# A change to a kernel

A Trainium2 kernel in raw Bass. Each change is traced through the code before it is run; then its result is given, and at the end why.

## The inputs

From the reference program:

~~~python
D_MODEL = 1024
BATCH = 1
SEQ = 256
DEPTH = 2
GRID_W = 64
CTX_LEN = 256
M_HEADS = 4
M_DQK = 128
M_DV = 256
M_CHUNK = 64
M_QK = M_HEADS * M_DQK
M_V = M_HEADS * M_DV
M_GATES = 2 * 2 * M_HEADS
A_HEADS = 8
A_KV_HEADS = 2
A_GROUP = A_HEADS // A_KV_HEADS
A_HD = 128
A_Q = A_HEADS * A_HD
A_KV = A_KV_HEADS * A_HD
Q_BLOCK = 128
ROPE_THETA = 10000.0
C_WIDTH = D_MODEL
CONV_K = 3
D_FF = 4 * D_MODEL
N_MOD = 6
EPS = 1e-6
COL_SIZES = (M_QK, M_QK, M_V, M_V, M_GATES, A_Q, A_KV, A_KV, C_WIDTH, C_WIDTH, C_WIDTH, D_MODEL, D_MODEL, D_MODEL)
IN_COLS = sum(COL_SIZES)
kernel_name = 'hybrid_mlstm_gqa_shortconv_prefix_block'
_drawn_inputs = setup_inputs
def setup_inputs(seed: int = 0) -> dict:
    key = jax.random.key(seed)
    ks = jax.random.split(key, 24)
    nrm = jax.random.normal
    f32 = jnp.float32
    ib = 0.1 * nrm(ks[8], (DEPTH, 2, 1, M_HEADS), f32)
    fb = 3.0 + jnp.linspace(0.0, 3.0, M_HEADS, dtype=f32)[None, None, None, :] + 0.1 * nrm(ks[9], (DEPTH, 2, 1, M_HEADS), f32)
    return {
        'x': nrm(ks[0], (BATCH, SEQ, D_MODEL), f32),
        'c': nrm(ks[1], (BATCH, D_MODEL), f32),
        'ctx': nrm(ks[2], (BATCH, CTX_LEN, D_MODEL), f32),
        'c_ctx': nrm(ks[3], (D_MODEL,), f32),
        'w_ada': nrm(ks[4], (DEPTH, D_MODEL, N_MOD * D_MODEL), f32) * (0.5 * D_MODEL ** -0.5),
        'b_ada': 0.02 * nrm(ks[5], (DEPTH, N_MOD * D_MODEL), f32),
        'norm1': 1.0 + 0.05 * nrm(ks[6], (DEPTH, D_MODEL), f32),
        'norm2': 1.0 + 0.05 * nrm(ks[7], (DEPTH, D_MODEL), f32),
        'w_in': nrm(ks[10], (DEPTH, D_MODEL, IN_COLS), f32) * D_MODEL ** -0.5,
        'mlstm_gate_b': jnp.concatenate([ib, fb], axis=2),
        'mlstm_norm': 1.0 + 0.05 * nrm(ks[11], (DEPTH, M_V), f32),
        'q_norm': 1.0 + 0.05 * nrm(ks[12], (DEPTH, A_HD), f32),
        'k_norm': 1.0 + 0.05 * nrm(ks[13], (DEPTH, A_HD), f32),
        'conv_w': nrm(ks[14], (DEPTH, CONV_K, C_WIDTH), f32) * CONV_K ** -0.5,
        'w_proj_m': nrm(ks[15], (DEPTH, M_V, D_MODEL), f32) * M_V ** -0.5,
        'w_proj_a': nrm(ks[16], (DEPTH, A_Q, D_MODEL), f32) * A_Q ** -0.5,
        'w_proj_c': nrm(ks[17], (DEPTH, C_WIDTH, D_MODEL), f32) * C_WIDTH ** -0.5,
        'w_out': nrm(ks[18], (DEPTH, D_MODEL, D_MODEL), f32) * D_MODEL ** -0.5,
        'w_up': nrm(ks[19], (DEPTH, D_MODEL, D_FF), f32) * D_MODEL ** -0.5,
        'w_down': nrm(ks[20], (DEPTH, D_FF, D_MODEL), f32) * D_FF ** -0.5,
        'final_norm': 1.0 + 0.05 * nrm(ks[21], (D_MODEL,), f32),
    }
def setup_inputs(seed=0):
    import zlib
    import numpy as np
    out = dict(_drawn_inputs(seed))
    spreads = {}
    factors = {'mlstm_norm': 8.0, 'q_norm': 8.0, 'k_norm': 8.0}
    for name, (base, spread) in spreads.items():
        noise = np.random.default_rng([zlib.crc32(name.encode()), seed]).standard_normal(out[name].shape)
        drawn = base * np.exp(spread * noise) if base else spread * noise
        out[name] = __import__('jax').numpy.asarray(drawn.astype(out[name].dtype))
    for name, factor in factors.items():
        out[name] = (out[name] * factor).astype(out[name].dtype)
    return out
~~~

## The kernel

This version passes the check below. Parts that the changes do not touch are left out, as marked.

~~~python
from contextlib import ExitStack
import numpy as np
import concourse.bass as bass
from concourse import mybir
F32 = mybir.dt.float32
F32R = mybir.dt.float32r
ALU = mybir.AluOpType
ACT = mybir.ActivationFunctionType
AX = mybir.AxisListType.X
P = 128
D = 1024
KT = D // P
DEPTH = 2
# ... lines 14 to 16 left out
TT = TOK // P
GRID_W = 64
MH, MQK, MV = 4, 128, 256
AH, AKV, AHD = 8, 2, 128
CONV_K = 3
FF = 4 * D
PC = 256
NB = PC // P
NC = D // PC
EPS = 1e-6
ROPE_THETA = 10000.0
ADAS = DEPTH * 6 * NC
RAW = 4
# ... lines 30 to 36 stand in the diff
for _n, _s in SIZES.items():
    COL[_n] = _at
# ... lines 39 to 107 left out
EPW = 1280
def spans_tt(l):
# ... lines 110 to 123 stand in the diff
             for g, group in enumerate(groups) if group["kind"] == "sum" for j in range(2)]
    for n, q in enumerate(pairs):
        q["home"] = "W" if n < FIRST_PAIRS or n % 2 else "G"
    assert len(pieces) == len(homes) and len(pieces) + 2 * len(pairs) == ADAS
    return groups, pieces, pairs
FIRST_PAIRS = 6
ADA_GROUPS, ADA, PAIRS = make_ada()
FILL_N2 = [2 * NC, 4 * NC]
FILL_N1 = 3 * NC
def make_plan():
    plan = []
    count = dict(panel=0, ada=0)
# ... lines 136 to 139 left out
    def panel(kind, l, c, b=0, k="panel"):
        plan.append(dict(k=k, kind=kind, l=l, c=c, b=b))
# ... lines 142 to 144 left out
    def step(k, l, **kw):
        plan.append(dict(k=k, l=l, **kw))
# ... lines 147 to 149 left out
    def row_turn(at, g):
# ... lines 151 to 154 left out
        for wait, k in ((1, "adarow"), (2, "adaturn"), (2, "modulation")):
            later(at + wait, k, g=g)
    def ada(n=1):
        for _ in range(n):
            a = count["ada"]
# ... lines 160 to 166 stand in the diff
        each = KT // len(sums) + (KT % len(sums) > 0)
        for i, at in enumerate(sums):
            later(at, "weighted", n=n, kts=(i * each, min(KT, (i + 1) * each)))
# ... lines 170 to 178 stand in the diff
    def head(kind, l, c, b=0):
        part(kind, l, c, b, 0, KH)
    def heads(l, n):
        step("heads", l, kind="mk" if n == 1 else "up", b=0)
    def spread_apply(l, n, fill=0):
        step("spread", l, n=n)
        ada(fill)
        for j in range(NC):
            step("apply", l, n=n, j=j)
        heads(l, n)
    for l in range(DEPTH):
        more = l < DEPTH - 1
        if l == 0:
# ... lines 192 to 218 stand in the diff
        step("gate_w", l)
        panel("mk", l, 0)
        panel("mk", l, 1)
# ... lines 222 to 349 left out
    for st in plan:
# ... lines 351 to 354 left out
    for i, st in enumerate(plan):
# ... lines 356 to 363 left out
    def use(st, name, bank):
        st["u"][name] = (bank, uses[bank])
        uses[bank] += 1
    start = dict(k="start", l=0, u={})
    use(start, "par2", 3)
    for st in plan:
        k = st["k"]
        if k == "mean":
            use(st, "ss", 3)
# ... lines 373 to 379 stand in the diff
                use(st, tt, 2 * tt)
# ... lines 381 to 395 left out
        elif k == "turn_x":
            for kt in range(KT // 2):
                use(st, kt, (0, 3)[kt % 2])
        elif k == "turn_params":
# ... lines 400 to 406 stand in the diff
                st["u"] = group_use[st["g"], "sum"]
        elif k == "adasum":
            if PAIRS[st["n"]]["j"] == 0:
                use(st, 0, (2, 1)[st["g"] % 2])
                group_use[st["g"], "sum"] = st["u"]
            else:
                st["u"] = group_use[st["g"], "sum"]
# ... lines 414 to 427 left out
        elif k == "weigh":
            whole = st["l"] < DEPTH - 1
# ... lines 430 to 452 left out
        elif k in ("scores", "probs"):
# ... lines 454 to 458 left out
PLAN, NPANELS = make_plan()
PANELS = [st for st in PLAN if st["k"] == "panel"]
def panel_no(kind, l, c, b=0):
    return next(st["p"] for st in PANELS if (st["kind"], st["l"], st["c"], st["b"]) == (kind, l, c, b))
def trunk(nc, x, c, ctx_in, c_ctx, w_ada, b_ada, norm1, norm2, w_in, gate_b, mnorm, qnorm, knorm, conv_w,
          w_pm, w_pa, w_pc, w_out, w_up, w_down, fnorm, consts, out):
    ctx = ExitStack()
    with ctx:
# ... lines 467 to 475 left out
        raw = at("raw", [P, RAW, KT, PC], F32, o); o += RAW * KT * PC * 4
        wL = at("wL", [P, RAW, KT, PC], F32R, o - RAW * KT * PC * 4)
        wH = at("wH", [P, HIGH, KT, PC], F32R, o); o += HIGH * KT * PC * 4
# ... lines 479 to 491 left out
        G = o
        merged = at("merged", [P, KT, TOK], F32, o); o += K16
        panel_bytes = KT * PC * 4
        T = G + K16
# ... lines 496 to 501 left out
        x_in = at("x_in", [P, TT, D], F32, G)
# ... lines 503 to 525 left out
        n_sq = at("n_sq", [P, 2, 2, TOK], F32, T)
# ... lines 527 to 540 left out
        mean_d, mean_h, eps = (small[:, i:i + 1] for i in range(3))
        eps_h = small[:, 12:13]
        n_sd, n_rs = small[:, 4:8], small[:, 8:12]
        f_ss, f_b = small[:, 16:24], small[:, 24:28]
        q_sd, q_rs = small[:, 16:24], small[:, 24:32]
        pars = [at(f"pars{i}", [P, P if i < 2 else 16], F32, o + 512 * i) for i in range(3)]; o += 1120
        A = o
        ada_rows = at("ada_rows", [P, 2, PC], F32, o); o += NB * TOK * 4
        modT = at("modT", [P, 2, 48, 2], F32, o); o += 768
# ... lines 550 to 555 left out
        gain = at("gain", [P, KT, 2], F32, o); o += 64
# ... lines 557 to 567 left out
        def sem(name):
            return ctx.enter_context(nc.semaphore(name))
        s_small = sem("small_loaded")
        s_par_rows = sem("param_rows_loaded")
        s_x = [sem(f"x_loaded{i}") for i in range(2)]
# ... lines 573 to 578 left out
        s_tables = sem("tables_loaded")
        ada_done = sem("ada_piece_done")
        s_raw = [sem(f"raw_loaded{i}") for i in range(RAW)]
        s_out = sem("out_stored")
        wH_ready = sem("weights_high_ready")
        wL_ready = sem("weights_rest_ready")
# ... lines 585 to 587 left out
        free = [sem(f"bank_free{i}") for i in range(4)]
        s_const = sem("constants_ready")
        s_silu = sem("silu_ready")
        s_cexp = sem("c_exp_ready")
        c_zeroed = sem("c_wide_zeroed")
        s_par = sem("params_ready")
# ... lines 594 to 599 stand in the diff
        gn_ready = sem("natural_gate_ready")
        ft_ready = sem("final_x_ready")
# ... lines 602 to 612 left out
        wL0_ready = sem("first_weights_rest_ready")
# ... lines 614 to 617 left out
        hf_ready = sem("h_float_ready")
        nt_ready = sem("normed_x_ready")
        hc_ready = sem("h_high_context_ready")
        hH_ready = sem("h_high_ready")
# ... lines 622 to 701 left out
        same_home = {a: [b for b in range(a) if ADA[b]["home"] == ADA[a]["home"]] for a in range(len(ADA))}
        same_pair = {n: [q for q in range(n) if PAIRS[q]["home"] == PAIRS[n]["home"]] for n in range(len(PAIRS))}
        pair_bank = {st["n"]: st["u"][0] for st in PLAN if st["k"] == "adasum"}
# ... lines 705 to 717 stand in the diff
        x_no = {}
        for st in PLAN:
# ... lines 720 to 737 left out
        def x_needed(st):
            l, n, j = st["l"], st["n"], st["j"]
            if n == 2:
                return x_no[l, "wo", 0, j] + 1
            return x_no[l - 1, "down", FF // D - 1, j] + 1
# ... lines 743 to 748 left out
        def norm_halves(st):
            return [(slice(CTX, TOK), 0)] + ([(slice(0, CTX), 1)] if norm_cols(st).start == 0 else [])
# ... lines 751 to 766 left out
        def bank(eng, u, what=None):
            b, n = u
            eng.wait_ge(full[b], n + 1)
            return pc[:, b, :]
        dchain = sem("vector_chain")
        def norm_cols(st):
            only_latent = st["l"] == DEPTH or (st["l"] == DEPTH - 1 and st["n"] == 2)
            return slice(CTX, TOK) if only_latent else slice(0, TOK)
        block = ctx.enter_context(nc.Block())
        @block.sync
        def _(sp):
# ... lines 778 to 807 left out
            def load_panel(p):
                to = raw[:, p % RAW, :, :]
                sp.dma_start(wide(to) if halved(PANELS[p]) else to, panel_source(PANELS[p])).then_inc(s_raw[p % RAW], 16)
            sp.dma_start(con[:, 0:FIRST_COLS], consts[:, 0:FIRST_COLS]).then_inc(s_small, 16)
            sp.dma_start(par_rows[2][0:8, :], c.rearrange("a (r q) -> (a r) q", q=P)).then_inc(s_small, 16)
# ... lines 813 to 824 stand in the diff
                    l = st["l"]
# ... lines 826 to 856 left out
        def _(pe):
# ... lines 858 to 905 left out
            def run_values(st):
# ... lines 907 to 909 left out
                for tt in range(TT):
# ... lines 911 to 914 left out
                    for k_ in range(KH):
# ... lines 916 to 918 left out
                        first, end = kt == 0, kt == KT - 1
# ... lines 920 to 925 left out
            def run_panel(st, kts=slice(0, KT)):
# ... lines 927 to 934 left out
                if p >= 2 and kts.start == 0:
# ... lines 936 to 946 stand in the diff
                    split_ready(0)
                    split_ready(KH)
                    for tt in range(TT):
                        dst = pp[:, slot, tt // 2, (tt % 2) * PC:(tt % 2 + 1) * PC]
                        ts_ = slice(tt * P, (tt + 1) * P)
                        for kt in range(KT):
                            pe.matmul(dst, hi[:, kt, ts_], wH[:, hs_, kt, :], start=kt == 0, stop=False)
# ... lines 954 to 959 left out
                for kt in range(KT)[kts]:
# ... lines 961 to 964 left out
                    first, end = kt == 0, kt == KT - 1
# ... lines 966 to 981 left out
            n_norm = 0
            for st in PLAN:
# ... lines 984 to 993 left out
                elif k == "turn_x":
                    half = st["half"]
# ... lines 996 to 1012 left out
                elif k == "mean":
                    b = claim(u["ss"])
# ... lines 1015 to 1021 stand in the diff
                    for tt in range(norm_cols(st).start // P, TT):
                        last = pe.matmul(b[:, tt:tt + 1], n_sum[:, tt * P:(tt + 1) * P], mean_d, start=True, stop=True)
# ... lines 1024 to 1030 stand in the diff
                    filled(last, u["rs"])
                elif k == "turn_nat":
                    half = st["half"]
                    pe.wait_ge(x_ready, x_no[l, "wo", 0, 2 * half + 1] + 1)
# ... lines 1035 to 1040 left out
                elif k == "gate_nat":
                    for i in range(2):
                        b = claim(u[i])
                        for c in range(2):
                            r = 2 * (2 * i + c)
                            last = pe.matmul(b[:, c * PC:(c + 1) * PC], row_sum[:, r:r + 1].to_broadcast([P, P]),
# ... lines 1047 to 1053 stand in the diff
                        pe.wait_ge(s_silu, 1)
                    pe.wait_ge(s_ada[home], 16 * (len(same_home[a]) + 1))
                    at_ = C_AT - 2 * i
                    for step_ in range(2):
# ... lines 1058 to 1066 stand in the diff
                elif k == "adasum":
                    n, j = st["n"], PAIRS[st["n"]]["j"]
# ... lines 1069 to 1248 left out
        def _(act):
# ... lines 1250 to 1259 left out
            n_norm = n_hf = 0
# ... lines 1261 to 1267 left out
            for st in PLAN:
                k, l, u = st["k"], st["l"], st["u"]
                if k == "start":
                    act.wait_ge(s_par, 2)
                    act.activation(c2e[:, :, :], c2[:, :, :], ACT.Exp, scale=-1.0).then_inc(s_cexp, 1)
                elif k == "first_split":
                    split(PANELS[st["p"]])
                elif k == "first_rest":
                    act.wait_ge(s_tables, 16)
                    act.activation(one_row[:, :], con[:, CONST_COLS - 16:CONST_COLS - 8], ACT.Copy).then_inc(one_row_ready, 1)
                elif k == "turn_x":
                    half = st["half"]
                    for kp in range(0, KT // 2, 2):
# ... lines 1281 to 1286 stand in the diff
                        split(nx)
                    kind, p, c_, b_ = st["kind"], st["p"], st["c"], st["b"]
                    slot = p % 2
                    ts_ = slice(0, TOK) if kind in ("mk", "ak") else cols(l)
                    src = pp[:, slot, :, ts_]
                    if kind in ("mk", "mq"):
                        act.wait_ge(panel_done, p + 1)
                        w = 1 if kind == "mk" else 0
                        act.activation(qk[:, 2 * c_:2 * c_ + 2, w, ts_], src, ACT.Copy,
                                       scale=1.0 if w else float(MQK) ** -0.5).then_inc(mqk_ready, 1)
                        act.wait_ge(mqk_ready, 4 * l + (c_ + 1 if w else 3 + c_))
                        act.sem_inc(slot_free[slot], 1)
                    elif kind == "mo":
                        act.wait_ge(panel_done, p + 1)
                        act.activation(sig_o[:, c_ % 2, :, ts_], src, ACT.Tanh, scale=0.5).then_inc(so_exp, 1)
                        act.wait_ge(so_exp, l * MH + c_ + 1)
                        act.sem_inc(slot_free[slot], 1)
                    elif kind in ("ak", "aq"):
# ... lines 1305 to 1309 left out
                        if j:
                            bk, un = next(q for q in PLAN if q["k"] == "qss" and q["l"] == l and q["j"] == j - 1)["u"][0]
# ... lines 1312 to 1332 left out
                    elif kind == "cu":
# ... lines 1334 to 1337 left out
                        for b in range(NB):
                            wt = pars[l][:, ROW_CONV + 2 * c_ + b:ROW_CONV + 2 * c_ + b + 1]
                            act.activation(c_acc[:, b, sg, :], c_u[:, b, sg, 0:LAT], ACT.Copy, scale=wt).then_inc(c1_ready, 1)
                    elif kind == "cb":
                        y_high(y_no[l, "c", c_], y_tmp[:, :, ts_], slice(2 * c_, 2 * c_ + 2), ts_)
                    elif kind == "up":
# ... lines 1344 to 1348 left out
                        act.sem_inc(slot_free[slot], 1)
# ... lines 1350 to 1359 stand in the diff
                        act.wait_ge(x_ready, x_needed(st))
                    if j == 0 and n_norm:
                        act.wait_ge(sq_used, 5 * n_norm)
                    elif j == 1 and n_norm:
                        act.wait_ge(nsum_ready, n_norm)
                    elif j >= 2:
# ... lines 1366 to 1373 stand in the diff
                elif k == "mean":
                    t0 = norm_cols(st).start // P
                    n_norm += 1
                    if n_norm == 1:
                        act.wait_ge(s_const, 4)
                    b = bank(act, u["ss"])
                    act.activation(n_sd[:, t0:TT], b[:, t0:TT], ACT.Sqrt, bias=eps).then_inc(sd_ready, 1)
                elif k == "turn_nat":
                    half = st["half"]
                    if half == 0:
                        act.wait_ge(h_ready, h_no[l, "m", NC - 1] + 1)
                    for tt in range(LAT // P):
                        b = bank(act, u[tt])
                        act.activation(x_nat[:, tt, half * (D // 2):(half + 1) * (D // 2)], b[:, :], ACT.Copy
                                       ).then_inc(free[u[tt][0]], 1)
                        last = u[tt]
                    act.wait_ge(free[last[0]], last[1] + 1)
# ... lines 1391 to 1399 left out
                elif k == "tail_end":
# ... lines 1401 to 1409 left out
                    def scale_half(tt):
                        act.wait_ge(fr_ready, tt + 1)
                        act.wait_ge(fn_ready, tt + 1)
                        act.activation(f_out[:, tt, 0:D // 2], f_out[:, tt, 0:D // 2], ACT.Copy,
                                       scale=n_rs[:, tt:tt + 1]).then_inc(fa_ready, 1)
# ... lines 1415 to 1420 left out
                elif k == "qss":
# ... lines 1422 to 1426 left out
                    act.activation(q_sd.rearrange("p (b t) -> p b t", b=NB)[:, :, 0:TT - t0],
                                   b[:, 0:NB * TT].rearrange("p (b t) -> p b t", b=NB)[:, :, 0:TT - t0],
                                   ACT.Sqrt, bias=eps_h if j else eps, scale=float(AHD) if j else 1.0).then_inc(qsd_ready, 1)
                elif k == "apply":
                    ts_ = slice(0, TOK) if not (l == DEPTH - 1 and st["n"] == 2) else cols(l)
# ... lines 1432 to 1434 left out
                    elif j == 0 and l:
# ... lines 1436 to 1442 stand in the diff
                        sh, _ = shift_scale(st["n"])
                        for hs, v in norm_halves(st):
                            i = act.activation(hH[:, kt, hs], n_t[:, kt % 2, hs], ACT.Identity,
                                               scale=gain[:, kt, v:v + 1], bias=modT[:, l, sh + kt, v:v + 1])
                            i.then_inc(hc_ready if v == 0 and len(norm_halves(st)) == 2 else hH_ready, 1)
# ... lines 1448 to 1451 left out
                elif k == "gate_exp":
# ... lines 1453 to 1455 left out
                    act.activation(rows["f_exp"][0:8, :], rows["f_exp"][0:8, :], ACT.Ln, bias=1.0).then_inc(fln_ready, 1)
# ... lines 1457 to 1463 left out
                elif k == "weigh":
                    h = st["h"]
                    act.wait_ge(gc_ready, l + 1)
                    if h:
                        bk, un = list(next(q for q in PLAN if q["k"] == "value" and q["l"] == l and q["h"] == h - 1)["u"].values())[-1]
                        act.wait_ge(full[bk], un + 1)
                    for d in range(2):
                        b = bank(act, u[f"m{d}"])
                        for s, row in enumerate(packed(l, d)):
                            for a, e, off in row:
                                last = act.activation(EP[:, d, off:off + e - a], b[:, m_cols(l, d, a, e)], ACT.Exp, scale=-1.0,
                                                      bias=g_col[:, d, s, d * MH + h:d * MH + h + 1])
# ... lines 1476 to 1500 left out
                elif k == "scores":
                    h = st["h"]
                    act.wait_ge(nb_ready, l * AH + h + 1)
                    for qt in range(2):
                        b = bank(act, u[qt])
                        act.activation(pr[:, qt * TOK:(qt + 1) * TOK], b[:, :], ACT.Exp, bias=anb[:, qt:qt + 1],
                                       scale=q_sc[:, h, qt:qt + 1], accum_out=asum[:, qt:qt + 1]).then_inc(p_exp, 1)
                    if 2 in u:
                        b = bank(act, u[2])
                        for qt in range(2):
                            act.activation(pr[:, 2 * TOK + qt * CTX:2 * TOK + (qt + 1) * CTX], b[:, qt * CTX:(qt + 1) * CTX],
                                           ACT.Exp, bias=anb[:, 2 + qt:3 + qt], scale=q_sc[:, h, 2 + qt:3 + qt],
                                           accum_out=asum[:, 2 + qt:3 + qt]).then_inc(p_exp, 1)
# ... lines 1514 to 1517 left out
                elif k == "ysplit":
                    j = st["j"]
                    no = y_no[l, "a", j]
                    bk, un = next(q for q in PLAN if q["k"] == "attend" and q["l"] == l and q["h"] == 2 * j + 1)["u"][0]
                    act.wait_ge(free[bk], un + 1)
# ... lines 1523 to 1532 left out
        def _(pool):
            pool.memset(c_wide[:, :, :], 0.0).then_inc(c_zeroed, 1)
            for a, e in ((0, 1), (1, 2), (2, 34)):
                pool.memset(ones_wide[:, a:e], float(a == 1)).then_inc(ones_ready, 1)
            pool.memset(eps_h, EPS * AHD).then_inc(s_const, 1)
# ... lines 1538 to 1549 stand in the diff
            n_norm = n_hf = n_hc = 0
            for st in PLAN:
                k, l, u = st["k"], st["l"], st["u"]
                if k == "panel":
                    kind, c_, b_ = st["kind"], st["c"], st["b"]
                    ts_ = cols(l)
                    if kind == "proj":
# ... lines 1557 to 1560 left out
                        else:
                            m = merged[:, 2 * c_:2 * c_ + 2, ts_]
                            pool.tensor_tensor(m, m, gs[:, :, ts_], ALU.add).then_inc(m_ready, 1)
                    elif kind == "cc" and c_ == 0:
                        pool.wait_ge(y_ready, y_no[l, "a", 3] + 1)
                        pool.wait_ge(panel_done, panel_no("gate", l, 1, 1) + 1)
                        pool.memset(c_u[:, :, :, 0:1], 0.0).then_inc(cpad, 1)
# ... lines 1568 to 1575 stand in the diff
                    if st["n"] == 1 and j == 0:
                        if l:
                            pool.wait_ge(panel_done, panel_no("down", l - 1, NC - 1, FF // D - 1) + 1)
# ... lines 1579 to 1584 stand in the diff
                        if norm_cols(st).start == 0:
                            n_hc += 1
                            pool.wait_ge(hc_ready, n_hc)
                        pool.wait_ge(hH_ready, h_no[l, st["n"]] + kt + 1)
                        pool.tensor_tensor(hL[:, kt, ts_], n_h[:, kt % 4, ts_], hH[:, kt, ts_].bitcast(F32),
                                           ALU.subtract).then_inc(h_ready, 1)
# ... lines 1591 to 1596 left out
                elif k == "gate_w":
                    pool.wait_ge(wgH_ready, l + 1)
                    pool.tensor_tensor(wg[:, :, 32:48], w_gate[:, :, :], wg[:, :, 0:16].bitcast(F32),
                                       ALU.subtract).then_inc(wg_ready, 1)
# ... lines 1601 to 1619 left out
                elif k == "msplit":
                    j = st["j"]
                    pool.wait_ge(hH_ready, h_no[l, "m", j] + 1)
                    pool.tensor_tensor(hL[:, 2 * j:2 * j + 2, cols(l)], merged[:, 2 * j:2 * j + 2, cols(l)],
                                       hH[:, 2 * j:2 * j + 2, cols(l)].bitcast(F32), ALU.subtract).then_inc(h_ready, 1)
        @block.vector
        def _(dve):
            count = [0]
            def link(ins):
                count[0] += 1
                ins.then_inc(dchain, 1)
                dve.wait_ge(dchain, count[0])
            def start_link(ins):
                count[0] += 1
                ins.then_inc(dchain, 1)
            def freed(ins, u):
                ins.then_inc(free[u[0]], 1)
            def split(st):
                p = st["p"]
                for i in range(2):
                    ks = slice(i * KH, (i + 1) * KH)
# ... lines 1641 to 1647 stand in the diff
                    up = u["par2"]
                    freed(dve.tensor_copy(pars[2][:, :], bank(dve, up)[:, 0:16]), up)
                    dve.wait_ge(free[up[0]], up[1] + 1)
                    dve.wait_ge(c_zeroed, 1)
                    dve.tensor_copy(c2[:, :, 0], pars[2][:, 0:8]).then_inc(s_par, 1)
                    dve.tensor_copy(c2[:, :, 1], pars[2][:, 8:16]).then_inc(s_par, 1)
                    dve.wait_ge(s_par, 2)
                    dve.wait_ge(s_cexp, 1)
                    link(dve.tensor_scalar(c2e[:, :, :], c2e[:, :, :], 1.0, None, ALU.add))
                    link(dve.reciprocal(c2e[:, :, :], c2e[:, :, :]))
                    dve.tensor_tensor(c2[:, :, :], c2[:, :, :], c2e[:, :, :], ALU.mult).then_inc(s_silu, 1)
                elif k == "turn_x":
                    half = st["half"]
                    for kp in range(1, KT // 2, 2):
# ... lines 1662 to 1667 stand in the diff
                    b = bank(dve, u[0])
                    if st["g"] >= 2:
                        bk, un = turned_use[st["g"] - 2]
                        dve.wait_ge(full[bk], un + 1)
                    freed(dve.tensor_copy(ada_rows[:, st["g"] % 2, :], b[:, 0:PC]), u[0])
                elif k == "turn_params":
# ... lines 1674 to 1676 left out
                    for i in range(DEPTH):
                        dve.wait_ge(free[u[i][0]], u[i][1] + 1)
# ... lines 1679 to 1681 left out
                    dve.wait_ge(dchain, count[0])
                    dve.sem_inc(s_par, 1)
                elif k == "panel":
# ... lines 1685 to 1767 left out
                    elif kind in ("wo", "down"):
# ... lines 1769 to 1783 left out
                        i.then_inc(x_ready, 1)
                        dve.wait_ge(x_half, n_half)
                        dve.wait_ge(dchain, count[0])
                        dve.wait_ge(x_ready, n + 1)
                        dve.sem_inc(slot_free[slot], 1)
                elif k == "modulation":
# ... lines 1790 to 1804 stand in the diff
                    dve.wait_ge(dchain, count[0])
                    if m_ == 2:
                        v = modT[:, l_, KT * 2:KT * 3, :]
                        link(dve.tensor_scalar(v, v, 0.5, None, ALU.mult))
                elif k == "weighted":
# ... lines 1810 to 1813 left out
                    if a == 0:
                        if n and PAIRS[n - 1]["j"]:
                            bk, un = pair_bank[n - 1]
                            dve.wait_ge(full[bk], un + 1)
# ... lines 1818 to 1834 left out
                elif k == "squares" and st["j"] < NC - 1:
# ... lines 1836 to 1842 left out
                    else:
                        dve.wait_ge(sq_used, 5 * n_norm + 2 * j - 1)
                        dve.tensor_tensor(to, to, sq[:, 0, :], ALU.add).then_inc(sq_used, 1)
                        dve.wait_ge(sq_used, 5 * n_norm + 2 * j)
                        dve.tensor_tensor(to, to, sq[:, 1, :], ALU.add).then_inc(sq_used, 1)
                elif k == "squares" and st["j"] == NC - 1:
# ... lines 1849 to 1851 left out
                    dve.wait_ge(sq_used, 5 * n_norm)
                    dve.wait_ge(sq_half, n_norm)
                    link(dve.tensor_tensor(to, to, sq[:, 0, :], ALU.add))
                    dve.wait_ge(sq_ready, NC * n_norm)
                    dve.tensor_tensor(to, to, sq[:, 1, :], ALU.add).then_inc(nsum_ready, 1)
                elif k == "mean":
                    t0 = norm_cols(st).start // P
# ... lines 1859 to 1887 stand in the diff
                            i = dve.tensor_scalar(n_h[:, kt % 4, hs], n_t[:, kt % 2, hs], gain[:, kt, v:v + 1],
                                                  modT[:, l, sh + kt, v:v + 1], ALU.mult, ALU.add)
# ... lines 1890 to 1895 stand in the diff
                    dve.wait_ge(gr_ready, 3 * l + 1)
                    dve.sem_inc(free[u["g"][0]], 1)
                    dve.tensor_copy(rows["g_back"][:, 0:CTX], rows["g_rows"][:, CTX - 1::-1]).then_inc(gr_ready, 1)
                    dve.tensor_copy(rows["g_back"][:, CTX:TOK], rows["g_rows"][:, TOK - 1:CTX - 1:-1]).then_inc(gr_ready, 1)
                elif k == "gate_sel":
                    R = {n: t[0:8, :] for n, t in rows.items()}
                    if l == 0:
                        dve.wait_ge(s_tables, 16)
# ... lines 1904 to 1906 left out
                    dve.wait_ge(free[u["f"][0]], u["f"][1] + 1)
                    dve.scalar_tensor_tensor(out=R["f_neg"], in0=R["f_pre"], scalar=-1.0, in1=R["f_pre"],
                                             op0=ALU.mult, op1=ALU.min).then_inc(fneg_ready, 1)
# ... lines 1910 to 2141 left out
~~~

## The check

Each version is built for the chip and then run in the instruction-level simulator with its race detector on. The run must end, and the outputs must be finite and agree with the reference within bounds. A version can fail by a data race, a semaphore race, a deadlock, NaN or inf, wrong values, a read of memory that it has not written, or a refusal by the build. The simulator fills memory that was never written with NaN and refuses most reads of bytes that still belong to an earlier tile.

## Change 1, to the kernel above

~~~diff
--- before.py
+++ after.py
@@ -30,7 +30,7 @@
 AHEAD = 2
 HIGH = 3
 KH = KT // 2
-WARM = 3
+WARM = 2
 KEEP = 2
 SIZES = dict(mq=512, mk=512, mv=1024, mo=1024, mg=16, aq=1024, ak=256, av=256, cu=D, cb=D, cc=D, g0=D, g1=D, g2=D)
 COL, _at = {}, 0
@@ -110,14 +110,16 @@
     late = list(range(CTX // P, TT))
     return late + list(range(CTX // P)) if l < DEPTH - 1 else late
 def make_ada():
-    groups = [dict(kind="pe", v=2, pieces=[(0, m, 2 * half + i) for m in range(2) for i in range(2)]) for half in range(2)]
+    groups = [dict(kind="pe", v=2, pieces=[(0, m, c) for m in range(2)]) for c in range(NC)]
     for l, m, kind, v in ((0, 2, "sum", 2), (0, 3, "sum", 2), (0, 4, "sum", 2), (0, 5, "pe", 2), (1, 0, "sum", 2),
                           (1, 1, "sum", 2), (1, 2, "sum", 1), (1, 3, "sum", 1), (1, 4, "pe", 2), (1, 5, "pe", 2)):
         groups.append(dict(kind=kind, v=v, pieces=[(l, m, c) for c in range(NC)]))
-    homes = ["H0", "H1", "H2", "H3", "Y0", "Y1", "Y2", "Y3"]
+    homes = ["H0", "H2", "H1", "H3", "Y0", "Y1", "Y2", "Y3"]
     homes += ["Y0", "Y1", "Y2", "Y3", "H0", "H1", "H2", "H3", "W0", "W1", "Y0", "Y1"]
     pieces = [dict(group=g, i=i, l=l, m=m, c=c) for g, group in enumerate(groups) if group["kind"] == "pe"
               for i, (l, m, c) in enumerate(group["pieces"])]
+    for q in pieces:
+        q["last"] = q["i"] == len(groups[q["group"]]["pieces"]) - 1
     for q, home in zip(pieces, homes):
         q["home"] = home
     pairs = [dict(group=g, j=j, l=group["pieces"][0][0], m=group["pieces"][0][1], v=group["v"])
@@ -160,7 +162,7 @@
             g = ADA[a]["group"]
             count["ada"] += 1
             step("ada", 0, a=a, g=g)
-            if a % NC == NC - 1 and a >= 2 * NC:
+            if ADA[a]["last"] and a >= 2 * NC:
                 row_turn(count["panel"], g)
     def pair(n, load, sums):
         later(load, "pairload", n=n)
@@ -170,9 +172,6 @@
         later(sums[-1] + 1, "adasum", n=n, g=PAIRS[n]["group"])
         if PAIRS[n]["j"]:
             row_turn(sums[-1] + 1, PAIRS[n]["group"])
-    def ada_end(g):
-        for k in ("adarow", "adaturn", "modulation"):
-            step(k, 0, g=g)
     def part(kind, l, c, b, a, e):
         panel(kind, l, c, b, k="part")
         plan[-1]["kts"] = (a, e)
@@ -192,27 +191,34 @@
             step("turn_x", l, half=0)
             step("turn_x", l, half=1)
             step("turn_params", l)
+            step("first_mean", l)
+            ada(2)
+            step("spread", l, n=1)
+            step("normed", l, j=0)
             for j in range(NC):
-                step("squares", l, n=1, j=j)
-            ada(2)
-            step("mean", l, n=1)
-            ada()
-            step("spread", l, n=1)
-            ada()
-            step("adarow", l, g=0)
-            step("adaturn", l, g=0)
-            step("modulation", l, g=0)
-            step("warm", l)
-            step("first_split", l, p=0)
-            step("apply", l, n=1, j=0)
-            step("apply", l, n=1, j=1)
-            head("mk", l, 0)
-            ada(4)
-            step("first_split", l, p=1)
-            ada_end(1)
-            head("mk", l, 1)
-            step("apply", l, n=1, j=2)
-            step("apply", l, n=1, j=3)
+                step("adarow", l, g=j)
+                if j < 2:
+                    step("adaturn", l, g=j)
+                    step("modulation", l, g=j)
+                if j == 0:
+                    step("warm", l)
+                    step("first_split", l, p=0)
+                elif j >= 2:
+                    part("mk", l, 1, 0, 2 * j - 2, 2 * j - 1)
+                    step("adaturn", l, g=j)
+                    step("modulation", l, g=j)
+                step("apply", l, n=1, j=j)
+                if j < NC - 1:
+                    step("normed", l, j=j + 1)
+                if j == 0:
+                    step("first_split", l, p=1)
+                elif j >= 2:
+                    part("mk", l, 1, 0, 2 * j - 1, 2 * j)
+                if j < NC - 1:
+                    part("mk", l, 0, 0, 2 * j, 2 * j + 2)
+                    if j == 0:
+                        part("mk", l, 1, 0, 0, 2)
+                    ada(2)
             step("first_rest", l)
         else:
             spread_apply(l, 1, 1)
@@ -373,7 +379,7 @@
         elif k == "spread":
             use(st, "rs", 3)
             spread_use = st["u"]
-        elif k == "apply":
+        elif k in ("apply", "normed"):
             st["u"] = spread_use
         elif k == "turn_nat":
             for tt in range(LAT // P):
@@ -400,7 +406,7 @@
             for i in range(DEPTH):
                 use(st, i, 0)
         elif k == "ada":
-            if st["a"] % NC == 0:
+            if ADA[st["a"]]["i"] == 0:
                 use(st, 0, (2, 1)[st["g"] % 2])
                 group_use[st["g"], "sum"] = st["u"]
             else:
@@ -594,6 +600,10 @@
         x_ready = sem("x_pair_ready")
         sd_ready = sem("deviation_ready")
         nrs_ready = sem("reciprocal_ready")
+        xsq_ready = sem("first_row_squares_ready")
+        x_sd_ready = sem("first_deviation_ready")
+        x_rs_ready = sem("first_reciprocal_ready")
+        gain_ready = sem("first_gain_ready")
         nsum_ready = sem("square_sums_ready")
         s_nat = sem("natural_rows_loaded")
         xn_ready = sem("natural_x_ready")
@@ -705,13 +715,12 @@
         turned_use = {st["g"]: st["u"][0] for st in PLAN if st["k"] == "adaturn"}
         ada_bank = {st["a"]: st["u"][0] for st in PLAN if st["k"] == "ada"}
         def ada_finished(eng, a):
-            if ADA[a]["i"] == NC - 1:
+            if ADA[a]["last"]:
                 b, n = ada_bank[a]
                 eng.wait_ge(full[b], n + 1)
             else:
-                eng.wait_ge(ada_done, sum(ADA[q]["i"] != NC - 1 for q in range(a + 1)))
+                eng.wait_ge(ada_done, sum(not ADA[q]["last"] for q in range(a + 1)))
         qk_order = [st["j"] for st in PLAN if st["k"] == "qrot" and st["l"] == 0]
-        x_turned = [next(st["u"][j] for st in PLAN if st["k"] == "turn_x" and st["half"] == 1) for j in range(NC)]
         mean_use = [st["u"]["ss"] for st in PLAN if st["k"] == "mean"]
         y_no, h_no = {}, {}
         n_y = n_h_ = n_x = 0
@@ -813,12 +822,12 @@
             sp.dma_start(par_rows[2][8:16, :], c_ctx.rearrange("(r q) -> r q", q=P)).then_inc(s_small, 16)
             sp.dma_start(x_in[:, 0:2, :], ctx_in[0].rearrange("(t p) d -> p t d", p=P)).then_inc(s_x[0], 16)
             sp.dma_start(x_in[:, 2:4, :], x[0].rearrange("(t p) d -> p t d", p=P)).then_inc(s_x[1], 16)
-            for a in range(NC):
+            for a in range(2):
                 load_ada(a)
             load_panel(0)
-            for a in range(NC, 2 * NC):
+            load_panel(1)
+            for a in range(2, 2 * NC):
                 load_ada(a)
-            load_panel(1)
             sp.dma_start(con[:, FIRST_COLS:CONST_COLS], consts[:, FIRST_COLS:CONST_COLS]).then_inc(s_tables, 16)
             for st in PLAN:
                 if st["k"] == "panel" and (st["kind"], st["c"]) == ("mk", 0):
@@ -936,11 +945,11 @@
                     pe.wait_ge(slot_free[slot], p // 2)
                 hs_, ls_ = p % HIGH, p % RAW
                 def split_ready(kt):
-                    if kt % KH == 0:
-                        if p == 0:
-                            pe.wait_ge(wL0_ready, kt // KH + 1)
-                        else:
-                            pe.wait_ge(wL_ready, 2 * p - 1 + kt // KH)
+                    if p == 0:
+                        if kt % 2 == 0:
+                            pe.wait_ge(wL0_ready, kt // 2 + 1)
+                    elif kt % KH == 0:
+                        pe.wait_ge(wL_ready, 2 * p - 1 + kt // KH)
                 hi, lo, ready, need = operand(st)
                 if kind == "av":
                     pe.wait_ge(ready, need(KT - 1))
@@ -1015,7 +1024,8 @@
                     n_norm += 1
                     if n_norm == 1:
                         pe.wait_ge(s_const, 4)
-                    else:
+                        pe.wait_ge(s_tables, 16)
+                    if KEEP:
                         for i in range(KEEP if norm_cols(st).start == 0 else KEEP - 1):
                             pe.matmul(b[:, LAT:2 * LAT], ident, ropeC, start=True, stop=True)
                     pe.wait_ge(nsum_ready, n_norm)
@@ -1024,7 +1034,10 @@
                     filled(last, u["ss"])
                 elif k == "spread":
                     b = claim(u["rs"])
-                    pe.wait_ge(nrs_ready, n_norm)
+                    if n_norm:
+                        pe.wait_ge(nrs_ready, n_norm)
+                    else:
+                        pe.wait_ge(x_rs_ready, 1)
                     for tt in range(norm_cols(st).start // P, TT):
                         last = pe.matmul(b[:, tt * P:(tt + 1) * P], n_rs[:, tt:tt + 1].to_broadcast([P, P]), ident,
                                          start=True, stop=True)
@@ -1047,7 +1060,7 @@
                                              ada_rows[:, st["g"] % 2, :], start=True, stop=True)
                         filled(last, u[i])
                 elif k == "ada":
-                    a, i = st["a"], ADA[st["a"]]["i"]
+                    a, i, end = st["a"], ADA[st["a"]]["i"], ADA[st["a"]]["last"]
                     home = ADA[a]["home"]
                     b = claim(u[0]) if i == 0 else pc[:, u[0][0], :]
                     if a == 0:
@@ -1058,9 +1071,9 @@
                         for q in range(4):
                             kt = 4 * step_ + q
                             last = pe.matmul(b[32 * q:32 * q + 32, 0:PC], c_wide[:, kt, at_:at_ + 32], ada_w[home][:, kt, :],
-                                             start=i == 0 and step_ == 0, stop=i == NC - 1 and step_ == 1,
+                                             start=i == 0 and step_ == 0, stop=end and step_ == 1,
                                              tile_position=(0, 32 * q))
-                    if i == NC - 1:
+                    if end:
                         filled(last, u[0])
                     else:
                         last.then_inc(ada_done, 1)
@@ -1281,6 +1294,16 @@
                         b = bank(act, u[kp])
                         act.activation(xT[:, 2 * kp:2 * kp + 2, half * LAT:(half + 1) * LAT],
                                        b.rearrange("p (j t) -> p j t", j=2), ACT.Copy).then_inc(free[u[kp][0]], 1)
+                    for tt in (2 * half, 2 * half + 1):
+                        act.wait_ge(s_x[half], 16)
+                        if tt:
+                            act.wait_ge(xsq_ready, tt)
+                        act.activation(n_sq[:, 0, :, :], x_in[:, tt, :].rearrange("p (a t) -> p a t", a=2), ACT.Square,
+                                       accum_out=n_sd[:, tt:tt + 1]).then_inc(xsq_ready, 1)
+                elif k == "first_mean":
+                    act.wait_ge(s_const, 4)
+                    act.wait_ge(xsq_ready, TT)
+                    act.activation(n_sd[:, :], n_sd[:, :], ACT.Sqrt, scale=1.0 / D, bias=eps).then_inc(x_sd_ready, 1)
                 elif k == "panel":
                     nx = next_panel(st)
                     if nx:
@@ -1350,10 +1373,7 @@
                         y_high(no, y_tmp[:, :, ts_], slice(2 * c_, 2 * c_ + 2), ts_)
                 elif k == "squares":
                     j, ts_ = st["j"], norm_cols(st)
-                    if l == 0 and st["n"] == 1:
-                        bk, un = x_turned[j]
-                        act.wait_ge(free[bk], un + 1)
-                    elif j == NC - 1:
+                    if j == NC - 1:
                         act.wait_ge(x_ready, x_needed(st) - 1)
                         act.wait_ge(x_half, halves_needed(st))
                     else:
@@ -1366,8 +1386,7 @@
                         act.wait_ge(sq_used, 5 * n_norm + 2 * j - 3)
                     if j == NC - 1:
                         act.activation(n_sq[:, 1, 0, ts_], xT[:, KT - 2, ts_], ACT.Square).then_inc(sq_half, 1)
-                        if not (l == 0 and st["n"] == 1):
-                            act.wait_ge(x_ready, x_needed(st))
+                        act.wait_ge(x_ready, x_needed(st))
                         act.activation(n_sq[:, 1, 1, ts_], xT[:, KT - 1, ts_], ACT.Square).then_inc(sq_ready, 1)
                     else:
                         act.activation(n_sq[:, j % 2, :, ts_], xT[:, 2 * j:2 * j + 2, ts_], ACT.Square).then_inc(sq_ready, 1)
@@ -1436,7 +1455,9 @@
                         act.wait_ge(panel_done, panel_no("up", l - 1, NC - 1, 3) + 1)
                         ada_finished(act, FILL_N1 + NC - 1)
                     elif j == 0:
-                        ada_finished(act, NC - 1)
+                        ada_finished(act, 1)
+                    if l == 0 and st["n"] == 1:
+                        act.wait_ge(gain_ready, j + 1)
                     for kt in (2 * j, 2 * j + 1):
                         act.wait_ge(nt_ready, n_hf + 1)
                         n_hf += 1
@@ -1538,12 +1559,11 @@
             pool.memset(mean_d, 1.0 / D).then_inc(s_const, 1)
             pool.memset(mean_h, 1.0 / AHD).then_inc(s_const, 1)
             pool.memset(eps, EPS).then_inc(s_const, 1)
-            def first_rest():
-                for i in range(2):
-                    ks = slice(i * KH, (i + 1) * KH)
-                    pool.wait_ge(wH_ready, i + 1)
-                    pool.tensor_tensor(wL[:, 0, ks, :], raw[:, 0, ks, :], wH[:, 0, ks, :].bitcast(F32),
-                                       ALU.subtract).then_inc(wL0_ready, 1)
+            def first_rest(j):
+                ks = slice(2 * j, 2 * j + 2)
+                pool.wait_ge(wH_ready, j // 2 + 1)
+                pool.tensor_tensor(wL[:, 0, ks, :], raw[:, 0, ks, :], wH[:, 0, ks, :].bitcast(F32),
+                                   ALU.subtract).then_inc(wL0_ready, 1)
             def y_rest(no, src, kts, ts_):
                 pool.wait_ge(yH_ready, no + 1)
                 pool.tensor_tensor(yL[:, kts, ts_], src, yH[:, kts, ts_].bitcast(F32), ALU.subtract).then_inc(y_ready, 1)
@@ -1568,8 +1588,6 @@
                         pool.memset(c_u[:, :, :, LAT + 1:LAT + 2], 0.0).then_inc(cpad, 1)
                     elif kind == "cb":
                         y_rest(y_no[l, "c", c_], y_tmp[:, :, ts_], slice(2 * c_, 2 * c_ + 2), ts_)
-                elif k == "first_split" and st["p"] == 0:
-                    first_rest()
                 elif k == "apply":
                     ts_ = slice(0, TOK) if not (l == DEPTH - 1 and st["n"] == 2) else cols(l)
                     j = st["j"]
@@ -1579,6 +1597,8 @@
                         else:
                             pool.wait_ge(s_par, 3)
                         pool.memset(wg[:, :, :].bitcast(F32), 0.0).then_inc(wgz_ready, 1)
+                    if st["n"] == 1 and l == 0:
+                        first_rest(j)
                     for kt in (2 * j, 2 * j + 1):
                         n_hf += 1
                         pool.wait_ge(hf_ready, n_hf)
@@ -1641,7 +1661,11 @@
                     dve.wait_ge(wH_ready, 2 * p + i + 1)
                     dve.tensor_tensor(wL[:, p % RAW, ks, :], raw[:, p % RAW, ks, :], wH[:, p % HIGH, ks, :].bitcast(F32),
                                       ALU.subtract).then_inc(wL_ready, 1)
-            n_norm = n_half = n_nt = 0
+            n_norm = n_half = 0
+            nt_no = {}
+            for q in PLAN:
+                if q["k"] == "apply" and q["j"] == 0:
+                    nt_no[q["l"], q["n"]] = KT * len(nt_no)
             for st in PLAN:
                 k, l, u = st["k"], st["l"], st["u"]
                 if k == "start":
@@ -1662,6 +1686,9 @@
                         b = bank(dve, u[kp])
                         freed(dve.tensor_copy(xT[:, 2 * kp:2 * kp + 2, half * LAT:(half + 1) * LAT],
                                               b.rearrange("p (j t) -> p j t", j=2)), u[kp])
+                elif k == "first_mean":
+                    dve.wait_ge(x_sd_ready, 1)
+                    dve.reciprocal(n_rs[:, :], n_sd[:, :]).then_inc(x_rs_ready, 1)
                 elif k == "first_split" and st["p"]:
                     split(PANELS[st["p"]])
                 elif k == "adarow":
@@ -1790,15 +1817,15 @@
                     g = st["g"]
                     b = bank(dve, u[0])[:, PC:PC + 16].rearrange("p (i c v) -> p c i v", i=NB, v=2)
                     pieces = ADA_GROUPS[g]["pieces"]
-                    n = 2 if g < 2 else NC
-                    for i in range(0, NC, n):
+                    n = min(len(pieces), NC) if g >= NC else 1
+                    for i in range(0, len(pieces), n):
                         l_, m_, c_ = pieces[i]
                         k0 = KT * m_ + 2 * c_
                         dst = modT[:, l_, k0:k0 + 2 * n, :].rearrange("p (c i) v -> p c i v", i=NB)
                         bias = pars[l_][:, ROW_ADA + k0:ROW_ADA + k0 + 2 * n].rearrange("p (c i) -> p c i", i=NB
                                                                                            ).unsqueeze(3).to_broadcast([P, n, NB, 2])
                         last = dve.tensor_tensor(dst, b[:, i:i + n], bias, ALU.add)
-                        if i + n < NC:
+                        if i + n < len(pieces):
                             start_link(last)
                     freed(last, u[0])
                     dve.wait_ge(free[u[0][0]], u[0][1] + 1)
@@ -1859,29 +1886,36 @@
                     dve.wait_ge(sd_ready, n_norm)
                     dve.sem_inc(free[u["ss"][0]], 1)
                     dve.reciprocal(n_rs[:, t0:TT], n_sd[:, t0:TT]).then_inc(nrs_ready, 1)
-                elif k == "apply":
-                    n = st["n"]
-                    ts_, hv = norm_cols(st), norm_halves(st)
+                elif k in ("apply", "normed"):
+                    n, j = (1 if k == "normed" else st["n"]), st["j"]
+                    first = (l, n) == (0, 1)
+                    ts_, hv = norm_cols(dict(st, n=n)), norm_halves(dict(st, n=n))
                     sh, sc = shift_scale(n)
                     r = ROW_N1 if n == 1 else ROW_N2
-                    whole = (l, n) != (0, 1)
-                    if st["j"] == 0 or st["j"] == 2 and not whole:
-                        ks = slice(0, KT) if whole else slice(2 * st["j"], 2 * st["j"] + KH)
+                    def make_gain(ks):
                         for v in range(2):
-                            start_link(dve.scalar_tensor_tensor(out=gain[:, ks, v], in0=modT[:, l, sc + ks.start:sc + ks.stop, v],
-                                                                scalar=1.0, in1=pars[l][:, r + ks.start:r + ks.stop],
-                                                                op0=ALU.add, op1=ALU.mult))
+                            i = dve.scalar_tensor_tensor(out=gain[:, ks, v], in0=modT[:, l, sc + ks.start:sc + ks.stop, v],
+                                                         scalar=1.0, in1=pars[l][:, r + ks.start:r + ks.stop],
+                                                         op0=ALU.add, op1=ALU.mult)
+                            if first and v:
+                                i.then_inc(gain_ready, 1)
+                            else:
+                                start_link(i)
                         dve.wait_ge(dchain, count[0])
-                    n_r = bank(dve, u["rs"])
-                    for kt in (2 * st["j"], 2 * st["j"] + 1):
+                        if first:
+                            dve.wait_ge(gain_ready, j + 1)
+                    def make_normed(kt):
+                        n_r = bank(dve, u["rs"])
                         if kt >= 2:
                             dve.wait_ge(hH_ready, h_no[l, n] + kt - 1)
+                            dve.wait_ge(dchain, count[0])
+                            dve.wait_ge(hf_ready, nt_no[l, n] + kt - 1)
                         i = dve.tensor_tensor(n_t[:, kt % 2, ts_], xT[:, kt, ts_], n_r[:, ts_], ALU.mult)
                         i.then_inc(nt_ready, 1)
-                        n_nt += 1
-                        dve.wait_ge(nt_ready, n_nt)
+                        dve.wait_ge(nt_ready, nt_no[l, n] + kt + 1)
                         if kt == KT - 1:
                             dve.sem_inc(free[u["rs"][0]], 1)
+                    def make_float(kt):
                         if kt >= 4:
                             dve.wait_ge(h_ready, h_no[l, n] + kt - 3)
                         for hs, v in hv:
@@ -1890,6 +1924,18 @@
                             if (hs, v) != hv[-1]:
                                 start_link(i)
                         i.then_inc(hf_ready, 1)
+                    if k == "normed":
+                        for kt in (2 * j, 2 * j + 1):
+                            make_normed(kt)
+                        continue
+                    if first:
+                        make_gain(slice(2 * j, 2 * j + 2))
+                    elif j == 0:
+                        make_gain(slice(0, KT))
+                    for kt in (2 * j, 2 * j + 1):
+                        if not first:
+                            make_normed(kt)
+                        make_float(kt)
                 elif k == "gate_tok":
                     b = bank(dve, u["g"])
                     dve.tensor_copy(rows["g_rows"][:, :], b[0:48, :]).then_inc(gr_ready, 1)
~~~

### Trace

1. Hunks in order.
- `WARM` 3→2.
- `make_ada`: groups 0 to 3 hold two pieces each, homes reordered to H0, H2, H1, H3, `last` added.
- `ada`: `row_turn` keyed on `last`; `ada_end` removed.
- Layer 0 plan: squares and mean replaced by `first_mean`, and `normed` and `part` steps interleaved.
- Bank uses: `normed` shares the spread bank; `ada` claims on `i == 0`.
- Four semaphores added; `ada_finished` changed; `x_turned` removed.
- Sync: load order.
- PE: `split_ready`, mean, spread, `ada`.
- ACT: row squares into `n_sq` and `n_sd`, `first_mean`, squares, apply waits.
- Pool: `first_rest(j)`.
- Vector: `nt_no`, `first_mean`, modulation, apply split into normed and float.

2. Counts. PE pieces are 4·2 + 3·4 = 20, and homes are 8 + 12 = 20. New groups 4 to 13 are old groups 2 to 11 shifted by two, so `g % 2` keeps every bank and `ada_rows` slot parity. Layer 0 issues `ada(2)` once, then three times, for a = 0..7, the same eight as before.

3. Do the homes survive early writes? Homes H0 to H3 cannot be placed from printed lines; a layout with two 8 KiB pieces in hH and two in hL fits the new order. Apply 0 needs a=0 and a=1: `ada_finished(act, 1)` waits `full` of group 0, since a=1 is `last`. Apply 2 waits `gain_ready` 3, which follows modulation 2, adarow 2 and the full bank of a=4, a=5. Matmuls complete in program order, as the Trainium skill's TensorE page states, so a=2, a=3 are done as well. Even a different placement of a=2, a=3 is touched first by apply 2 or 3, unless the layout is unlike this guess.

4. New squares. `x_in[:, tt, :]` is 1024 elements, viewed as [2,512]; `n_sq[:, 0]` is [2,512]. `x_in` is 4·1024·4 = 16 KiB from G and `n_sq` starts at G + K16, so they do not overlap if K16 is what its name says. Row writes are serialized: `wait_ge(xsq_ready, tt)` for tt = 1, 2, 3. Square reads x after `s_x[half]`. `first_mean` waits `xsq_ready` 4 and `s_const` 4 (eps_h, mean_d, mean_h, eps), and computes sqrt(sum/D + eps). Column tt holds tokens tt·128+p, as spread expects. No earlier `n_sd` content is read.

5. Can another writer hit `x_in` while ACT reads it? The Pool's `wg` memset waits only `s_par` 3, which does not cover ACT's reads. The place of `wg` is left out. The `s_par` wait points to the parameter rows, loaded at the same time as `x_in`, so those are disjoint from it; this stays a small risk. `n_t` writes follow `x_sd_ready`, `x_rs_ready` and the spread's `full`, so both ACT's reads and PE's transposes are ordered before them.

6. Does the vector engine see all of xT in `normed`? Even pairs come from ACT before the row squares; `x_sd_ready` is raised by a later ACT instruction on a strict FIFO queue. Odd pairs come from the vector engine itself, before its reciprocal, whose completion returns through PE's spread. Both are covered.

7. The n_t ring. Normed 0 writes kt 0, 1 and raises `nt_ready` to 2. Apply 0 makes gain[0:2] and floats 0, 1. Normed 1, kt=2, waits `hH_ready` 1, `dchain`, `hf_ready` 1: both readers of slot 0 are finished. kt=3 waits 2 and 2. Normed 3, kt=7, waits `hH_ready` 6 and `hf_ready` 6, then frees rs once. Float kt=4 waits `h_ready` 1. For the next norm `nt_no` is 8 and kt=2 waits `hf_ready` 9, which float 0 of that norm raises.

8. Gain. v=0 increments `dchain`, v=1 increments `gain_ready`. The vector engine waits both. ACT waits only `gain_ready`, yet reads v=0. That needs in-order completion on the vector queue. The same reliance carries Pool's read of both n_h halves after one `hf_ready`, and the Trainium skill's PSUM page calls the queue strict FIFO. Shift values in modT were written earlier and waited for.

9. Is there a cycle? Bank rs is held through normed 3. If adaturn needed bank 3, modulation 1 would wait on it; but the old plan also ran adaturn 0 while rs was held and before any apply, so that use is elsewhere. Loop j=0: adarow 0, adaturn 0, modulation 0, gain 1, apply 0, then normed 1; ACT splits panel 1 after apply 0, and the vector engine's split of panel 1 follows its normed 1, which needs only ACT's apply 0. j=1: PE's part mk0 (0,2) needs `wL0_ready` 1 and two `h_ready`; Pool gives these before PE reaches a=2. j=3: adarow 3 waits `turned_use[1]`, already issued. No cycle appears.

10. Weight residue. Pool raises `wL0_ready` 1, 2, 3, 4 for kt pairs; PE waits kt//2+1 at kt = 0, 2, 4, 6. Pool waits `wH_ready` 1, 1, 2, 2, so ACT has read raw before wL overwrites it. For panel 1 the vector split raises `wL_ready` 1 and 2, awaited at kt=0 and kt=4.

11. Parts. mk0 takes (0,2), (2,4), (4,6). mk1 takes (0,2), (2,3), (3,4), (4,5), (5,6). Both leave 6 and 7 to the later `panel`. The line choosing where a panel resumes is left out; a fixed KH there would add kt 4 and 5 twice. The printed lines do not show this, and `kts=(a, e)` is a general range.

12. Modulation. For g < 4, n=1: i=0 gives m=0, k0=2c; i=1 gives m=1, k0=8+2c; each writes two columns by two v. Rows 4 to 7 of the ada output are products with zeros, finite. g ≥ 4 keeps n=4. Gain for kt 2j, 2j+1 reads exactly columns 8+2j and 8+2j+1, just written.

13. Later norms. All `n_norm` counters start at 0 for the layer 0 second norm, consistently on PE, ACT and vector: `nsum_ready` 1, `sq_ready` 4, `sd_ready` 1. Skipped guards for `n_norm` 0 are covered by the `x_ready` waits. The first mean now reads `ropeC` after `s_tables` 16. Spread picks `x_rs_ready` with `n_norm` 0. Uses of `mean_use` are left out.

14. Weighing. No fault is certain on the printed lines. The unseen resume point of parts and the unseen address of `wg` carry the remaining risk. The riskiest new access is the early overwrite of n_t in `normed`, closed by `dve.wait_ge(hf_ready, nt_no[l, n] + kt - 1)` with the `hH_ready` wait. The expectation is a pass.

Verdict before the run: it passes the check (chance of passing: 77 in 100).

### Result

The version passed the check. It also gave the right result on a Trainium2 chip.

## Why change 1 passed

A near version failed with a data race:

~~~text
RaceCondition: Single-core race (core 0)
WRITE(n_t_115) without proper synchronization with prior op READ(n_t_115) which is DVE instruction #23, but this WRITE is only synchronized with DVE instructions through #22.
[cut]
~~~

From that version to this one:

~~~diff
--- before.py
+++ after.py
@@ -1909,4 +1909,6 @@
                         if kt >= 2:
                             dve.wait_ge(hH_ready, h_no[l, n] + kt - 1)
+                            dve.wait_ge(dchain, count[0])
+                            dve.wait_ge(hf_ready, nt_no[l, n] + kt - 1)
                         i = dve.tensor_tensor(n_t[:, kt % 2, ts_], xT[:, kt, ts_], n_r[:, ts_], ALU.mult)
                         i.then_inc(nt_ready, 1)
~~~

The easy place to break is the two-slot buffer `n_t[:, kt % 2, ts_]`. For the first norm, the plan now runs `apply` j (two `make_float` calls) and then `normed` j+1, which overwrites both slots.

A slot has two reading engines. ACT makes `hH` from it, and `hH_ready` covers that read. The vector engine's own `make_float` reads it in two halves: the first increments `dchain` through `start_link`, the last increments `hf_ready`.

The near version waited only for `hH_ready`. ACT starts on `nt_ready` and never waits for the floats, so the vector reads stayed uncovered. The message says exactly this: the write to `n_t` is ordered through #22 but not after the read, DVE #23. Which half #23 is, is not printed; it is likely one of the `make_float` reads.

`dve.wait_ge(dchain, count[0])` and `dve.wait_ge(hf_ready, nt_no[l, n] + kt - 1)` cover both. At kt=2 the second asks for 1, the float of kt 0.

In the old order, the wait on `nt_ready` for write kt+1, issued after float kt, protected the slot. Later norms keep that order.

The rule, that queue order alone does not order a same-engine overwrite on the vector engine, comes from the message; the Trainium skill's VectorE page reports only read-after-write hazards. Whether the near version misbehaves on a chip: not run.

The trace in hindsight. The forecast was right. Step 7 decided it: kt=2 waits `hH_ready` 1, `dchain` and `hf_ready` 1, and step 14 named that access as the riskiest. One label in step 9 is wrong: the part mk0 (0,2) is issued in loop pass j=0, before `ada(2)` brings a=2 and a=3, not in j=1. The waits named there are right, and the conclusion of no cycle does not change. 

Steps 3, 5, 9, 11 and 12 rested partly on left-out lines: the homes' addresses, the place of `wg`, adaturn's bank, the panel's resume point and the zero rows of the ada output. Step 8 took completion order from "strict FIFO", wording that speaks of queue order. The pass settles for the simulator that none of these breaks the check. The chip run gave the right result there, which does not prove every ordering safe.

To carry over. When a fused loop of write and read on a small ring is split so that several reads precede the next writes, list every reader of a slot, the writing engine's own included, and find a wait for each part of each read before the overwrite.
